# A change to a kernel

A Trainium2 kernel in Tile for eight cores. Each change is traced through the code before it is run; then its result is given, and at the end why.

## The inputs

From the reference program:

~~~python
D_MODEL = 1024
BATCH = 1
SEQ = 1024
DEPTH = 1
CHUNK = 64
HEAD_DIM = 64
A_HEADS = 4
A_LEFT_CHUNKS = 8
A_MAX_REL = 128
B_HEADS = 4
C_HEADS = 4
IDX_HEADS = 4
IDX_DIM = 64
TOPK_MAX = 256
N_BRANCH = 3
MIX_W = 256
D_FF = 2816
CONV_W = 3
Q_BLOCK = 128
ROPE_THETA = 10000.0
EPS = 1e-6
NEG = -1e30
COL_SIZES = (MIX_W, MIX_W, MIX_W,
             MIX_W, MIX_W, MIX_W, B_HEADS,
             MIX_W, HEAD_DIM, HEAD_DIM,
             IDX_HEADS * IDX_DIM, IDX_DIM, IDX_HEADS,
             N_BRANCH * D_MODEL)
N_IN = sum(COL_SIZES)
kernel_name = "hybrid_streaming_encoder"
_drawn_inputs = setup_float32
def setup_float32(seed: int = 0) -> dict:
    key = jax.random.key(0)
    ks = jax.random.split(key, 16)
    f32 = jnp.float32
    nrm = lambda k, shape, s: jax.random.normal(k, shape, f32) * s
    return {
        'x': nrm(ks[0], (BATCH, SEQ, D_MODEL), 1.0),
        'c': nrm(ks[1], (BATCH, D_MODEL), 1.0),
        'w_ada': nrm(ks[2], (DEPTH, D_MODEL, 6 * D_MODEL), D_MODEL ** -0.5),
        'b_ada': nrm(ks[3], (DEPTH, 6 * D_MODEL), 0.01),
        'norm_g': 1.0 + nrm(ks[4], (DEPTH, 4, D_MODEL), 0.05),
        'w_in': nrm(ks[5], (DEPTH, D_MODEL, N_IN), D_MODEL ** -0.5),
        'b_gate': nrm(ks[6], (DEPTH, N_BRANCH, D_MODEL), 0.01),
        'rel_table': nrm(ks[7], (DEPTH, A_HEADS, 2 * A_MAX_REL + 1), 0.2),
        'b_forget': jax.random.uniform(ks[8], (DEPTH, B_HEADS), f32, 1.0, 4.0),
        'w_branch': nrm(ks[9], (DEPTH, N_BRANCH, MIX_W, D_MODEL), MIX_W ** -0.5),
        'w_out': nrm(ks[10], (DEPTH, D_MODEL, D_MODEL), D_MODEL ** -0.5),
        'w_up': nrm(ks[11], (DEPTH, D_MODEL, 2 * D_FF), D_MODEL ** -0.5),
        'conv_w': nrm(ks[12], (DEPTH, CONV_W, D_FF), CONV_W ** -0.5),
        'conv_b': nrm(ks[13], (DEPTH, D_FF), 0.01),
        'w_down': nrm(ks[14], (DEPTH, D_FF, D_MODEL), D_FF ** -0.5),
    }
def setup_float32(seed=0):
    import zlib
    import numpy as np
    out = dict(_drawn_inputs(seed))
    spreads = {}
    factors = {'b_ada': 2.851, 'b_gate': 28.165, 'rel_table': 4.098, 'conv_b': 8.0}
    for name, (base, spread) in spreads.items():
        noise = np.random.default_rng([zlib.crc32(name.encode()), seed]).standard_normal(out[name].shape)
        drawn = base * np.exp(spread * noise) if base else spread * noise
        out[name] = __import__('jax').numpy.asarray(drawn.astype(out[name].dtype))
    for name, factor in factors.items():
        out[name] = (out[name] * factor).astype(out[name].dtype)
    return out
def setup_inputs():
    return {k: jnp.asarray(v).astype(jnp.bfloat16) for k, v in setup_float32(0).items()}
~~~

## The kernel

This version passes the check below. Parts that the changes do not touch are left out, as marked.

~~~python
import numpy as np
import ml_dtypes
from concourse import mybir
import concourse.bass as bass
BF = mybir.dt.bfloat16
F16 = mybir.dt.float16
F32 = mybir.dt.float32
AL = mybir.AluOpType
AF = mybir.ActivationFunctionType
AX = mybir.AxisListType
G8 = [list(range(8))]
NEG = -1e30
# ... lines 13 to 15 left out
def _consts():
    bf = ml_dtypes.bfloat16
    ident = np.eye(128, dtype=np.float32)
    anti = ident[::-1].copy()
    cb = np.concatenate([ident, anti, np.ones((128, 128), np.float32)], 1).astype(bf)
    tri = np.triu(np.ones((128, 128), np.float32))
    pw = np.tile((2.0 ** -np.arange(0, 32)).astype(np.float32)[None], (128, 1))
    cf = np.concatenate([tri - 1.0, np.ones((128, 128), np.float32), pw], 1).astype(np.float32)
    q = np.arange(128)[:, None]
    bm = np.zeros((2, 128, 2, 1024), np.float32)
    for dl in range(8):
        k = np.arange(128)[None]
        a = np.zeros((128, 128), np.float32)
        if dl == 0:
            a[(q < 64) & (k >= 64)] = NEG
        if dl == 4:
            a[(q >= 64) & (k < 64)] = NEG
        if dl > 4:
            a[:] = NEG
        b = np.zeros((128, 128), np.float32)
        if dl == 0:
            b[k > q] = NEG
        for w, m in ((0, a), (1, b)):
            bm[w, :, 0, (7 - dl) * 128:(8 - dl) * 128] = m
            bm[w, :, 1, dl * 128:(dl + 1) * 128] = m.T
    pos = np.arange(1024, dtype=np.float32)
    inv = (10000.0 ** (-np.arange(0, 64, 2, dtype=np.float32) / 64)).astype(np.float32)
    ang = np.tile((pos[:, None] * inv[None]).T, (4, 1))
    rot = np.zeros((128, 128), np.float32)
    for h in range(2):
# ... lines 46 to 53 stand in the diff
        fl[c, :, 0] = float(c < 4)
        fl[c, :, 1] = float(c >= 4)
        if c >= 4:
            fl[c, :, 4 + c - 4] = 1.0
# ... lines 58 to 71 stand in the diff
    dscr = nc.dram_tensor("d_scr", [512], BF)
    pid = nc.sync.partition_id()
    isb = pid // 4
    colh = pid * 64 + isb * 512
    x_d = ins["x"][0]
    win = ins["w_in"][0].rearrange("(k p) n -> p k n", p=128)
    wad = ins["w_ada"][0].rearrange("(k p) n -> p k n", p=128)
    wup = ins["w_up"][0].rearrange("(k p) n -> p k n", p=128)
    wdn = ins["w_down"][0].rearrange("(k p) n -> p k n", p=128)
    wbr = ins["w_branch"][0].rearrange("b (k p) n -> p (b k) n", p=128)
    wou = ins["w_out"][0].rearrange("(k p) n -> p k n", p=128)
    def pool(fn, **kw):
        cm = fn(**kw)
# ... lines 85 to 91 stand in the diff
        return ZP.tile(shape, dt, name=name, tag=name, offset=int(kb * 1024))
    cPS, PS = pool(tc.psum_pool, name="psb", bufs=2)
    cPB, PB = pool(tc.psum_pool, name="pss", bufs=4)
    def big(dt=F32, n=1024):
        return PS.tile([128, n], dt, name="big")
    def sml(dt=F32, n=512):
        return PB.tile([128, n], dt, name="sml")
    mm = nc.tensor.matmul
    V = nc.vector
    S = nc.scalar
# ... lines 102 to 104 left out
    def ld(out, src, nbytes, win_=1 << 20):
        d = nc.sync.dma_start(out=out, in_=src)
        acc = 0
        for i_, b_ in reversed(issued):
            acc += b_
            if acc >= win_:
                tc.add_manual_dep(d.ins, i_.name, SYNC, reason="pace")
                break
        issued.append((d.ins, nbytes))
        return d
    cMS = tc.manual_schedule()
    cMS.__enter__()
    MB = 1 << 20
    cb = T([128, 384], BF, "cb")
    P1 = T([88, 128], BF, "P1")
    ld(P1[32:40, :], ins["c"][0].rearrange("(k p) -> k p", p=128), 2048)
    ld(P1[0:32, :], ins["norm_g"][0].rearrange("a (k p) -> (a k) p", p=128), 8192)
    ld(P1[40:88, :], ins["b_ada"][0].rearrange("(k p) -> k p", p=128), 12288)
    ld(cb[:], cb_d[:, :], 98304)
    ident = cb[:, 0:128]
    anti = cb[:, 128:256]
    onesb = cb[:, 256:384]
    wa1 = Z(32, [128, 8, 256], BF, "wa1")
    ld(wa1[:], wad[:, :, bass.ds(pid * 256, 256)], MB // 2)
    xo = T([128, 1024], BF, "xo")
# ... lines 130 to 162 stand in the diff
    S.activation(out=dum[:, 0:1], in_=mhalf[:, 0:1], func=AF.Tanh)
    P1T = T([128, 88], F32, "P1T")
    p = sml(BF, 1024)
    nc.tensor.transpose(p[:, 0:88], P1[:], ident[0:88, 0:88])
    V.tensor_copy(out=P1T[:], in_=p[:, 0:88])
    ngT, cT, baT = P1T[:, 0:32], P1T[:, 32:40], P1T[:, 40:88]
    cth = T([128, 8], F32, "cth")
    S.activation(out=cth[:], in_=cT, func=AF.Tanh, scale=0.5)
    cact = T([128, 8], BF, "cact")
    ch = T([128, 8], F32, "ch")
    V.tensor_scalar(out=ch[:], in0=cT, scalar1=0.5, scalar2=None, op0=AL.mult)
    V.scalar_tensor_tensor(out=cact[:], in0=cth[:], scalar=1.0, in1=ch[:], op0=AL.add, op1=AL.mult)
    m1 = T([128, 2], F32, "m1")
    p = sml()
    for f in range(2):
        for k in range(8):
            mm(p[:, f:f + 1], lhsT=wa1[:, k, f * 128:f * 128 + 128], rhs=cact[:, k:k + 1], start=k == 0, stop=k == 7)
    V.tensor_copy(out=m1[:], in_=p[:, 0:2])
    def gather(dst, srcap, pat="R p f -> S p R f", kind="repeat"):
        with tc.collective(replica_groups=G8, shared_outs=[dst], sems=1) as cc:
            (rv,) = cc.sems
            n = cc.remote_dma_broadcast_einops(dst, srcap, remote_sem=rv, **{kind: pat})
            cc.wait_inc(rv, n, acquire=[dst])
    def rstd(out, src, n):
        V.tensor_scalar(out=out, in0=src, scalar1=1.0 / 1024, scalar2=1e-6, op0=AL.mult, op1=AL.add)
# ... lines 188 to 194 left out
    with tc.collective(replica_groups=G8, shared_outs=[M1[:]], sems=1) as cc:
        n_ = cc.remote_dma_broadcast_einops(M1[:], m1[:], remote_sem=cc.sems[0], repeat="R p f -> S p R f")
        S.activation(out=jq[:], in_=xo[:], func=AF.Square, accum_out=s0[:, 0:1])
        rstd(s0[:, 1:2], s0[:, 0:1], 1)
        V.tensor_scalar(out=xn[:], in0=xo[:], scalar1=s0[:, 1:2], scalar2=None, op0=AL.mult)
        cc.wait_inc(cc.sems[0], n_, acquire=[M1[:]])
    M1f = M1[:].rearrange("p r f -> p (r f)")
    V.tensor_tensor(out=b1[:], in0=M1f[:, 0:8], in1=baT[:, 0:8], op=AL.add)
    V.tensor_tensor(out=a1[:], in0=M1f[:, 8:16], in1=baT[:, 8:16], op=AL.add)
    V.scalar_tensor_tensor(out=a1[:], in0=a1[:], scalar=1.0, in1=ngT[:, 0:8], op0=AL.add, op1=AL.mult)
    hTo = T([128, 8, 128], BF, "hTo")
    hTh = [Z(16, [128, 8, 512], BF, "hTh0"), Z(24, [128, 8, 512], BF, "hTh1")]
    for q4 in range(4):
        p = sml(BF, 1024)
        for e in range(2):
            k = q4 * 2 + e
            nc.tensor.transpose(p[:, e * 128:e * 128 + 128], xn[:, k * 128:k * 128 + 128], ident)
        for e in range(2):
            k = q4 * 2 + e
            if q4 % 2 == 0:
# ... lines 215 to 268 stand in the diff
    ld(dscr[0:256].rearrange("(a f) -> a f", a=1), drow[:], 0)
# ... lines 270 to 344 stand in the diff
    mb = T([128, 2], BF, "mb")
    sc = Z(77, [128, 1024], BF, "sc")
    ck = Z(79, [128, 1024], BF, "ck")
    gt = Z(81, [128, 1024], BF, "gt")
# ... lines 349 to 351 left out
    for n in range(2):
        sl = slice(n * 512, n * 512 + 512)
        p = sml()
        for h in range(4):
            mm(p[:], lhsT=dw[:, h, :], rhs=rl[:, h, sl], start=h == 0, stop=h == 3)
        S.activation(out=ck[:, sl], in_=p[:], func=AF.Copy)
        V.tensor_reduce(out=st[:, n:n + 1], in_=ck[:, sl], axis=AX.X, op=AL.max, apply_absolute_value=True)
        if n == 0:
            V.tensor_tensor(out=sc[:, sl], in0=ck[:, sl], in1=adm[:, sl], op=AL.add)
    V.tensor_tensor(out=st[:, 2:3], in0=st[:, 0:1], in1=st[:, 1:2], op=AL.max)
    V.tensor_scalar(out=mb[:, 0:1], in0=st[:, 2:3], scalar1=1.02, scalar2=1e-30, op0=AL.mult, op1=AL.add)
    V.tensor_tensor(out=W[:], in0=pw2, in1=mb[:, 0:1].to_broadcast([128, 32]), op=AL.mult)
    V.tensor_tensor(out=sc[:, sl], in0=ck[:, sl], in1=adm[:, sl], op=AL.add)
    BM, BMT = bm[:, 0:1024], bm[:, 1024:2048]
    tz = T([128, 256], BF, "tz")
    tz2 = T([128, 256], BF, "tz2")
    bff = T([128, 4], F32, "bff")
    f1 = T([128, 8, 4], F32, "f1")
# ... lines 370 to 372 left out
    pf = T([128, 8], F32, "pf")
    ncum = T([128, 8], F32, "ncum")
    c3 = T([128, 3, 8], BF, "c3")
    maxf = T([128, 8], F32, "maxf")
# ... lines 377 to 383 stand in the diff
            mm(p[:], lhsT=wqk[:, k, :], rhs=hT(k, n * 4, 4), start=k == 0, stop=k == 7)
        S.activation(out=qTa[0:64, n * 512:n * 512 + 512], in_=p[0:64, :], func=AF.Copy, scale=0.125)
        S.activation(out=kTa[0:64, n * 512:n * 512 + 512], in_=p[64:128, :], func=AF.Copy)
    def forget1():
        g.tensor_copy(out=bff[:], in_=bfo[:])
        g.tensor_tensor(out=f1[:], in0=fb[:], in1=bff[:].rearrange("p (a f) -> p a f", a=1).to_broadcast([128, 8, 4]), op=AL.add)
        g.tensor_tensor(out=f1[:], in0=f1[:], in1=fl[:, 4:8].rearrange("p (a f) -> p a f", a=1).to_broadcast([128, 8, 4]), op=AL.mult)
        g.tensor_tensor(out=f1[:, :, 0:2], in0=f1[:, :, 0:2], in1=f1[:, :, 2:4], op=AL.add)
        g.tensor_tensor(out=fo[:], in0=f1[:, :, 0], in1=f1[:, :, 1], op=AL.add)
        S.activation(out=fa[:], in_=fo[:], func=AF.Abs)
        S.activation(out=fa[:], in_=fa[:], func=AF.Exp, scale=-1.0)
        S.activation(out=fa[:], in_=fa[:], func=AF.Ln, bias=1.0)
        g.tensor_scalar(out=lf[:], in0=fo[:], scalar1=0.0, scalar2=None, op0=AL.min)
        g.tensor_tensor(out=lf[:], in0=lf[:], in1=fa[:], op=AL.subtract)
        g.tensor_scalar(out=lf[:], in0=lf[:], scalar1=fl[:, 1:2], scalar2=-1.0, op0=AL.mult, op1=AL.mult)
    def forget2a():
        V.tensor_tensor_scan(out=pf[:], data0=onesb[:, 0:1].to_broadcast([128, 8]), data1=lf[:], initial=0.0, op0=AL.mult, op1=AL.add)
    def forget2():
        p = sml()
        mm(p[:, 0:8], lhsT=tri, rhs=lf[:], start=True, stop=False)
        mm(p[:, 0:8], lhsT=onesf, rhs=pf[:], start=False, stop=True)
        S.activation(out=ncum[:], in_=p[:, 0:8], func=AF.Copy)
        for c in range(3):
            g.tensor_copy(out=c3[:, c, :], in_=ncum[:])
            if c < 2:
                g.tensor_tensor(out=ncum[:], in0=ncum[:], in1=c3[:, c, :], op=AL.subtract)
    def forget3():
        for n in range(2):
            p = sml()
            for t in range(4):
                mm(p[96:99, t * 128:t * 128 + 128], lhsT=c3[:, :, n * 4 + t], rhs=ident, start=True, stop=True, tile_position=(0, 96))
            S.activation(out=kTa[96:99, n * 512:n * 512 + 512], in_=p[96:99, :], func=AF.Copy)
    def bias1():
        p = sml()
        mm(p[:, 0:256], lhsT=anti, rhs=F[:], start=True, stop=True)
        S.activation(out=tz[:], in_=p[:, 0:256], func=AF.Copy, scale=fl[:, 0:1])
        g.tensor_tensor(out=BMT[:, 0:256], in0=BMT[:, 0:256], in1=tz[:], op=AL.add)
    def bias2():
        p = sml(BF, 1024)
        for dl in range(2):
            nc.tensor.transpose(p[:, (1 - dl) * 128:(2 - dl) * 128], tz[:, dl * 128:dl * 128 + 128], ident)
        S.activation(out=tz2[:], in_=p[:, 0:256], func=AF.Copy)
        g.tensor_tensor(out=BM[:, 768:1024], in0=BM[:, 768:1024], in1=tz2[:], op=AL.add)
    def pass1(i):
        w = (i + 1) * 128
        p = big()
        for n in range(0, w, 512):
            e = min(w, n + 512)
            o = (7 - i) * 128
            mm(p[:, n:e], lhsT=ident, rhs=BM[:, o + n:o + e], start=True, stop=False)
            mm(p[:, n:e], lhsT=qTa[:, i * 128:i * 128 + 128], rhs=kTa[:, n:e], start=False, stop=True)
        S.activation(out=abs_[i % 4][:, 0:w], in_=p[:, 0:w], func=AF.Copy)
    def pmax(i):
        w = (i + 1) * 128
        V.tensor_scalar(out=jab[:, 0:w], in0=abs_[i % 4][:, 0:w], scalar1=1.0, scalar2=None, op0=AL.mult, op1=AL.max, accum_out=maxf[:, i:i + 1])
    def negrow(n):
        sl = slice(n * 4, n * 4 + 4)
        V.tensor_scalar(out=negm[:, sl], in0=maxf[:, sl], scalar1=-1.0, scalar2=None, op0=AL.mult)
        p = sml()
        for i in range(4):
            mm(p[64:65, i * 128:i * 128 + 128], lhsT=negm[:, n * 4 + i:n * 4 + i + 1], rhs=ident, start=True, stop=True, tile_position=(0, 64))
        S.activation(out=qTa[64:65, n * 512:n * 512 + 512], in_=p[64:65, :], func=AF.Copy)
    PT = {}
    PTO = [64 * 1024]
    def pass2(j):
        w = (8 - j) * 128
        p = big()
        for n in range(0, w, 512):
            e = min(w, n + 512)
            mm(p[:, n:e], lhsT=ident, rhs=BMT[:, n:e], start=True, stop=False)
            mm(p[:, n:e], lhsT=kTa[:, j * 128:j * 128 + 128], rhs=qTa[:, j * 128 + n:j * 128 + e], start=False, stop=True)
        pt = Z(PTO[0] / 1024, [128, w], BF, "PT%d" % j)
# ... lines 456 to 473 stand in the diff
        for f in range(4):
            for k in range(8):
                mm(p[:, f:f + 1], lhsT=wa2[:, k, f * 128:f * 128 + 128], rhs=cact[:, k:k + 1], start=k == 0, stop=k == 7)
        S.activation(out=m2[:], in_=p[:, 0:4], func=AF.Copy)
    def wbload():
        w = Z(136, [128, 6, 1024], BF, "wb")
        for k in range(0, 6, 2):
# ... lines 481 to 487 stand in the diff
    tt = T([128, NIT + 2], F32, "tt")
    dd = T([128, NIT + 2], F32, "dd")
    cn = T([128, NIT + 2], F32, "cn")
    V.memset(tt[:, 0:1], 0.0)
# ... lines 492 to 494 left out
    def abpv():
        for hf in range(2):
            p = sml()
            pv = p[:, 0:260].rearrange("p (i d) -> p i d", i=4)
# ... lines 499 to 505 stand in the diff
        if i == 0:
            forget1()
# ... lines 508 to 517 stand in the diff
            forget3()
            for q_ in range(4):
                pass1(q_)
        elif i == 6:
# ... lines 522 to 525 left out
        elif i == 7:
            pmax(2)
            pmax(3)
            pass1(6)
# ... lines 530 to 535 stand in the diff
            pmax(5)
        elif i == 9:
# ... lines 538 to 544 stand in the diff
        elif i == 10:
            pass2(3)
    for i in range(NIT):
        V.tensor_scalar(out=ck[:], in0=sc[:], scalar1=tt[:, i:i + 1], scalar2=None, op0=AL.is_ge, op1=AL.add, accum_out=cn[:, i:i + 1])
        V.tensor_scalar(out=dd[:, i:i + 1], in0=cn[:, i:i + 1], scalar1=255.5, scalar2=W[:, i:i + 1], op0=AL.is_ge, op1=AL.mult)
        V.scalar_tensor_tensor(out=tt[:, i + 1:i + 2], in0=dd[:, i:i + 1], scalar=W[:, i + 1:i + 2], in1=tt[:, i:i + 1], op0=AL.subtract, op1=AL.add)
        fill(i)
    wb, wo = late["wb"], late["wo"]
    lohi = T([128, 4], F32, "lohi")
    V.tensor_tensor(out=lohi[:, 0:1], in0=tt[:, NIT:NIT + 1], in1=W[:, NIT:NIT + 1], op=AL.subtract)
    V.tensor_tensor(out=lohi[:, 1:2], in0=tt[:, NIT:NIT + 1], in1=W[:, NIT:NIT + 1], op=AL.add)
    V.tensor_scalar(out=ck[:], in0=sc[:], scalar1=lohi[:, 0:1], scalar2=None, op0=AL.is_ge)
    S.activation(out=ms[:], in_=ck[:], func=AF.Copy, scale=-NEG, bias=NEG)
    pass2(4)
# ... lines 559 to 568 stand in the diff
    pre = Z(44, [128, 1024], F32, "pre")
    V.tensor_tensor_scan(out=pre[:], data0=onesb[:, 0:1].to_broadcast([128, 1024]), data1=eq[:], initial=0.0, op0=AL.mult, op1=AL.add)
    V.tensor_scalar(out=gt[:], in0=pre[:], scalar1=lohi[:, 3:4], scalar2=NEG, op0=AL.is_gt, op1=AL.mult)
    V.tensor_tensor(out=eq[:], in0=eq[:], in1=gt[:], op=AL.mult)
    V.tensor_tensor(out=ms[:], in0=eq[:], in1=ms[:], op=AL.add)
    for hf in range(2):
        pv = pvs[hf]
        V.reciprocal(out=rc[:, hf * 4:hf * 4 + 4], in_=pv[:, :, 64])
        V.tensor_tensor(out=yab[:, hf * 4:hf * 4 + 4, :], in0=pv[:, :, 0:64], in1=rc[:, hf * 4:hf * 4 + 4].rearrange("p (i a) -> p i a", a=1).to_broadcast([128, 4, 64]), op=AL.mult)
# ... lines 578 to 580 left out
    yc = T([128, 4, 64], BF, "yc")
    pcs = [Z(104 + 2 * h, [128, 1024], BF, "pc%d" % h) for h in range(4)]
    pts = [Z(112 + 2 * h, [128, 1024], BF, "ptc%d" % h) for h in range(4)]
    gather(ya2[:], yab[:], "R p S f -> S p R f", "rearrange")
# ... lines 585 to 591 stand in the diff
    def ctr(h):
        p = sml(BF, 1024)
        for j in range(8):
            nc.tensor.transpose(p[:, j * 128:j * 128 + 128], pcs[h][:, j * 128:j * 128 + 128], ident)
        if h == 2:
            S.activation(out=pts[h][:], in_=p[:], func=AF.Copy)
        else:
            V.tensor_copy(out=pts[h][:], in_=p[:])
    yT = T([128, 6, 128], BF, "yT")
    def cpv(hp):
        p = sml()
        pv = p[:, 0:130].rearrange("p (i d) -> p i d", i=2)
# ... lines 604 to 610 stand in the diff
        p = sml(BF, 1024)
        nc.tensor.transpose(p[:, 0:128], yc[:, hp * 2:hp * 2 + 2, :].rearrange("p h d -> p (h d)"), ident)
        V.tensor_copy(out=yT[:, 4 + hp, :], in_=p[:, 0:128])
    prs = T([128, 8, 128], BF, "prs")
    ysb = [T([128, 512], BF, "ysb0"), T([128, 512], BF, "ysb1")]
    pt_ = T([128, 512], BF, "pt_")
    def bprod(b, half):
        p = sml()
        for f in range(4):
            d = half * 4 + f
            for k in range(2):
                mm(p[:, f * 128:f * 128 + 128], lhsT=wb[:, b * 2 + k, d * 128:d * 128 + 128], rhs=yT[:, b * 2 + k, :], start=k == 0, stop=k == 1)
        return p
    def abranch(half):
        pv = prs[:, half * 4:half * 4 + 4, :].rearrange("p f s -> p (f s)")
        for b in range(2):
            p = bprod(b, half)
            tgv = tg[:, b * 8 + half * 4:b * 8 + half * 4 + 4, :].rearrange("p f s -> p (f s)")
            S.activation(out=ysb[b][:], in_=p[:], func=AF.Copy)
            g.tensor_tensor(out=pv if b == 0 else pt_[:], in0=tgv, in1=ysb[b][:], op=AL.mult)
# ... lines 631 to 638 stand in the diff
        nc.tensor.transpose(p[:, k * 128:k * 128 + 128], yf[:, k * 128:k * 128 + 128], ident)
    S.activation(out=yT[:, 0:4, :].rearrange("p k s -> p (k s)"), in_=p[:, 0:512], func=AF.Copy)
    catt(2)
    ctr(0)
    abranch(0)
    catt(3)
# ... lines 645 to 656 stand in the diff
    M2f = M2[:].rearrange("p r f -> p (r f)")
    mod2 = T([128, 32], F32, "mod2")
    g.tensor_tensor(out=mod2[:], in0=M2f, in1=baT[:, 16:48], op=AL.add)
    G12 = T([128, 16], BF, "G12")
    g.tensor_tensor(out=G12[:, 0:8], in0=mod2[:, 0:8], in1=ngT[:, 8:16], op=AL.mult)
    g.tensor_scalar(out=G12[:, 0:8], in0=G12[:, 0:8], scalar1=0.5, scalar2=None, op0=AL.mult)
    g.tensor_tensor(out=G12[:, 8:16], in0=mod2[:, 24:32], in1=ngT[:, 24:32], op=AL.mult)
    a2 = T([128, 8], F32, "a2")
    g.tensor_tensor(out=a2[:], in0=mod2[:, 16:24], in1=ngT[:, 16:24], op=AL.mult)
    g.tensor_tensor(out=a2[:], in0=a2[:], in1=ngT[:, 16:24], op=AL.add)
# ... lines 667 to 669 left out
    def gbc(w):
        p = big()
        for k in range(8):
            mm(p[:, k * 128:k * 128 + 128], lhsT=G12[:, w * 8 + k:w * 8 + k + 1].to_broadcast([128, 128]), rhs=ident, start=True, stop=True)
        S.activation(out=Gb[:, w, :], in_=p[:], func=AF.Copy)
    p = sml(BF, 1024)
    nc.tensor.transpose(p[:, 0:88], P2[:], ident[0:88, 0:88])
    S.activation(out=P2T[:], in_=p[:, 0:88], func=AF.Copy)
    cyt(1)
    S.activation(out=dum[:, 1:2], in_=mhalf[:, 0:1], func=AF.Gelu_apprx_tanh)
    mT = T([128, 8, 128], BF, "mT")
    for half in range(2):
# ... lines 682 to 688 stand in the diff
    pys = []
    for n in range(2):
        p = sml()
        for k in range(8):
# ... lines 693 to 699 stand in the diff
    def rs(col):
        V.tensor_scalar(out=s2[:, col + 2:col + 3], in0=s2[:, col:col + 1], scalar1=s2[:, col + 1:col + 2], scalar2=1e-6, op0=AL.add, op1=AL.add)
        g.tensor_tensor(out=s2[:, col + 2:col + 3], in0=s2[:, col + 2:col + 3], in1=mhalf[:, 0:1], op=AL.pow)
        return s2[:, col + 2:col + 3]
    def norm2(pys, scale, w):
        S.activation(out=jq[:, hs_[0]], in_=pys[0][:], func=AF.Square, scale=scale, accum_out=s2[:, 0:1])
        S.activation(out=jq[:, hs_[1]], in_=pys[1][:], func=AF.Square, scale=scale, accum_out=s2[:, 1:2])
        V.tensor_tensor(out=yG[:, hs_[0]], in0=pys[0][:], in1=Gb[:, w, hs_[0]], op=AL.mult)
        r = rs(0)
        V.tensor_tensor(out=yG[:, hs_[1]], in0=pys[1][:], in1=Gb[:, w, hs_[1]], op=AL.mult)
        return r
    wp = big()
    for i in range(19):
        mm(wp[:, 0:512], lhsT=mT[:, i % 8, :], rhs=wo[:, i % 8, 0:512], start=i == 0, stop=i == 18)
    r = norm2(pys, 0.5 / 32, 0)
    for n in range(2):
        V.scalar_tensor_tensor(out=x1[:, hs_[n]], in0=yG[:, hs_[n]], scalar=r, in1=xo[:, hs_[n]], op0=AL.mult, op1=AL.add)
        S.activation(out=jq[:, hs_[n]], in_=x1[:, hs_[n]], func=AF.Square, scale=1.0 / 32, accum_out=s2[:, 4 + n:5 + n])
    r2 = rs(4)
    V.tensor_scalar(out=x1b[:, hs_[0]], in0=x1[:, hs_[0]], scalar1=r2, scalar2=None, op0=AL.mult)
    S.activation(out=x1b[:, hs_[1]], in_=x1[:, hs_[1]], func=AF.Copy, scale=r2)
    h2T = T([128, 8, 130], BF, "h2T")
    for k0, k1 in ((0, 4), (4, 7), (7, 8)):
        p = sml(BF, 1024)
        for k in range(k0, k1):
            nc.tensor.transpose(p[:, (k - k0) * 128:(k - k0) * 128 + 128], x1b[:, k * 128:k * 128 + 128], ident)
        for k in range(k0, k1):
            pk = p[:, (k - k0) * 128:(k - k0) * 128 + 128]
            if k0 == 4:
                S.activation(out=h2T[:, k, 2:130], in_=pk, func=AF.Identity, scale=a2[:, k:k + 1], bias=b2[:, k:k + 1])
            else:
                V.tensor_scalar(out=h2T[:, k, 2:130], in0=pk, scalar1=a2[:, k:k + 1], scalar2=b2[:, k:k + 1], op0=AL.mult, op1=AL.add)
    hl = T([128, 16], BF, "hl")
    V.tensor_copy(out=hl[:].rearrange("p (k c) -> p k c", c=2), in_=h2T[:, :, 128:130])
    hall = T([128, 8, 16], BF, "hall")
    gather(hall[:], hl[:])
    gT = T([128, 22, 128], BF, "gT")
# ... lines 737 to 741 left out
        for c0, cw in fcols:
# ... lines 743 to 754 left out
    for c0, cw in fcols:
# ... lines 756 to 761 left out
        S.activation(out=gT[:, c0 // 128:c0 // 128 + nf, :].rearrange("p f s -> p (f s)"), in_=p[:, 0:cw], func=AF.Copy)
    cbT = P2T[:, 0:22]
    cwT = P2T[:, 22:88].rearrange("p (j f) -> p j f", j=3)
    hm = T([128, 8, 16], F32, "hm")
    V.tensor_tensor(out=hm[:], in0=hall[:], in1=fl[:, 8:16].rearrange("p (r a) -> p r a", a=1).to_broadcast([128, 8, 16]), op=AL.mult)
    hs = T([128, 16], F32, "hs")
    V.tensor_reduce(out=hs[:], in_=hm[:].rearrange("p r f -> p f r"), axis=AX.X, op=AL.add)
    V.tensor_copy(out=h2T[:, :, 0:2], in_=hs[:].rearrange("p (k c) -> p k c", c=2))
    pys = [PS.tile([128, 512], F32, name="py_") for n in range(2)]
    cvs = {}
    def wdown(fs, ns=(0, 1)):
# ... lines 773 to 775 left out
    def gelu(ci, eng):
        c0, cw = fcols[ci]
        nf = cw // 128
        gl = Z(142 + (ci % 2), [128, 4, 128], BF, "gl%d" % ci)
        S.activation(out=gl[:, 0:nf, :], in_=cvs[ci][:, 0:nf, :], func=AF.Gelu_apprx_tanh)
        eng.tensor_tensor(out=uT[:, c0 // 128:c0 // 128 + nf, :], in0=gl[:, 0:nf, :], in1=gT[:, c0 // 128:c0 // 128 + nf, :], op=AL.mult)
    for ci, (c0, cw) in enumerate(fcols):
# ... lines 783 to 806 left out
    yG = Z(144, [128, 1024], F32, "yG2")
# ... lines 808 to 814 left out
        V.scalar_tensor_tensor(out=yo[:], in0=yG[:, hs_[n]], scalar=r, in1=x1[:, hs_[n]], op0=AL.mult, op1=AL.add)
        yos.append(yo)
    with tc.collective(replica_groups=G8, shared_outs=[fin[:]], sems=2) as cc:
        ns = [cc.remote_dma_broadcast_einops(fin[:, n, :, :], yos[n][:], remote_sem=cc.sems[n], repeat="R p f -> S p R f") for n in range(2)]
        for n in range(2):
            cc.wait_inc(cc.sems[n], ns[n], acquire=[fin[:, n, :, :]])
# ... lines 821 to 824 left out
~~~

## The check

Each version is built for the chip and then run in the instruction-level simulator with its race detector on. The run must end, and the outputs must be finite and agree with the reference within bounds. A version can fail by a data race, a semaphore race, a deadlock, NaN or inf, wrong values, a read of memory that it has not written, or a refusal by the build. The simulator fills memory that was never written with NaN and refuses most reads of bytes that still belong to an earlier tile. Tile gives a tile its slot at its first write; tiles of one tag take their slots in the order in which the code first writes them, while other ready work may be reordered; a deadlock over slots is found when the kernel is built.

## Change 1, to the kernel above

~~~diff
--- before.py
+++ after.py
@@ -46,8 +46,7 @@
         for i in range(32):
             rot[h * 64 + 32 + i, h * 64 + i] = -1.0
             rot[h * 64 + i, h * 64 + 32 + i] = 1.0
-    cs = np.concatenate([np.cos(ang), np.sin(ang), rot], 1).astype(np.float16)
-    cso = np.stack([np.concatenate([np.cos(ang)[:, c * 128:c * 128 + 128], np.sin(ang)[:, c * 128:c * 128 + 128]], 1) for c in range(8)]).astype(np.float16)
+    cso = np.stack([np.concatenate([np.cos(ang)[:, c * 128:c * 128 + 128], np.sin(ang)[:, c * 128:c * 128 + 128], rot], 1) for c in range(8)]).astype(np.float16)
     fl = np.zeros((8, 128, 16), np.float32)
     adm = np.zeros((8, 128, 1024), np.float32)
     for c in range(8):
@@ -58,14 +57,13 @@
         if c > 0:
             fl[c, :, 8 + c - 1] = 1.0
         adm[c] = np.where((np.arange(1024) // 64)[None] > ((c * 128 + np.arange(128)) // 64)[:, None], NEG, 0.0)
-    return cb, cf, bm.reshape(2, 128, 2048).astype(bf), cs, cso, fl, adm.astype(bf)
+    return cb, cf, bm.reshape(2, 128, 2048).astype(bf), cso, fl, adm.astype(bf)
 def kernel(tc, ins, outs):
     nc = tc.nc
-    cb_n, cf_n, bm_n, cs_n, cso_n, fl_n, adm_n = _consts()
+    cb_n, cf_n, bm_n, cso_n, fl_n, adm_n = _consts()
     cb_d = nc.inline_tensor(cb_n, name="c_bf")
     cf_d = nc.inline_tensor(cf_n, name="c_f")
     bm_d = nc.inline_tensor(bm_n, name="c_bm")
-    cs_d = nc.inline_tensor(cs_n, name="c_cs")
     cso_d = nc.inline_tensor(cso_n, name="c_cso")
     fl_d = nc.inline_tensor(fl_n, name="c_fl")
     adm_d = nc.inline_tensor(adm_n, name="c_adm")
@@ -85,7 +83,7 @@
         return cm, cm.__enter__()
     cP, P = pool(tc.sbuf_pool, name="per", bufs=1)
     cZ, ZP = pool(tc.sbuf_pool, name="zone", bufs=1)
-    TAGS = {"kiT": "a2k", "mT": "a2k", "x1b": "a2k", "kcT": "b2k", "h2T": "b2k", "yo0": "ysb0", "yo1": "ysb1", "gT": "tg", "hm": "tz", "F": "tz2", "yc": "tz2"}
+    TAGS = {"mT": "a2k", "x1b": "a2k", "yo0": "ysb0", "yo1": "ysb1", "gT": "tg", "hm": "tz", "F": "tz2", "yc": "tz2"}
     def T(shape, dt, name):
         return P.tile(shape, dt, name=name, tag=TAGS.get(name, name))
     def Z(kb, shape, dt, name):
@@ -130,33 +128,60 @@
     ld(xo[:], x_d[bass.ds(pid * 128, 128), :], MB // 4)
     relr = T([1, 257], BF, "relr")
     ld(relr[:], ins["rel_table"][0][bass.ds(pid % 4, 1), :], 514)
+    cso = Z(141, [128, 384], F16, "cso")
     wC = Z(44, [128, 8, 712], BF, "wC")
     for k in range(0, 8, 2):
         ld(wC[:, k:k + 2, :], win[:, k:k + 2, 1536:2248], 364544, 1500000)
+    ld(cso[:], cso_d[bass.ds(pid, 1), :, :].rearrange("a p f -> (a p) f"), 98304, MB)
+    rotm = cso[:, 256:384]
     bfo = T([128, 4], BF, "bfo")
     ld(bfo[:], ins["b_forget"][0:1, :].to_broadcast([128, 4]), 1024)
-    bg = T([6, 512], BF, "bg")
-    ld(bg[:], ins["b_gate"][0].rearrange("b (h d) -> (b h) d", h=2), 6144)
+    bg3 = T([3, 128], BF, "bg3")
+    ld(bg3[:], ins["b_gate"][0].flatten()[bass.ds(pid * 384, 384)].rearrange("(a f) -> a f", a=3), 768)
     P2 = T([88, 128], BF, "P2")
     ld(P2[0:22, :], ins["conv_b"][0].rearrange("(k p) -> k p", p=128), 5632)
     ld(P2[22:88, :], ins["conv_w"][0].rearrange("a (k p) -> (a k) p", p=128), 16896)
     fl = T([128, 16], F32, "fl")
     ld(fl[:], fl_d[bass.ds(pid, 1), :, :].rearrange("a p f -> (a p) f"), 8192)
-    cso = Z(141, [128, 256], F16, "cso")
-    ld(cso[:], cso_d[bass.ds(pid, 1), :, :].rearrange("a p f -> (a p) f"), 65536, MB // 2)
-    cs = Z(136, [128, 2176], F16, "cs")
-    ld(cs[:], cs_d[:, :], 557056, 700000)
-    cosT, sinT, rotm = cs[:, 0:1024], cs[:, 1024:2048], cs[:, 2048:2176]
     wqk = Z(142, [128, 8, 128], BF, "wqk")
-    ws = Z(144, [128, 8, 132], BF, "ws")
-    ld(ws[:, :, 0:64], win[:, :, bass.ds(colh + 512, 64)], MB // 4)
+    ws = Z(144, [128, 8, 64], BF, "ws")
     ld(wqk[:, :, 0:64], win[:, :, bass.ds(colh, 64)], MB // 4)
     ld(wqk[:, :, 64:128], win[:, :, bass.ds(colh + 256, 64)], MB // 4)
+    ld(ws[:], win[:, :, bass.ds(colh + 512, 64)], MB // 4)
     adm = T([128, 1024], BF, "adm")
     ld(adm[:], adm_d[bass.ds(pid, 1), :, :].rearrange("a p f -> (a p) f"), MB // 4)
     cf = T([128, 288], F32, "cf")
     ld(cf[:], cf_d[:, :], 147456)
     tri, onesf, pw2 = cf[:, 0:128], cf[:, 128:256], cf[:, 256:288]
+    qcT = T([128, 4, 128], BF, "qcT")
+    qiT = T([64, 4, 128], BF, "qiT")
+    kvo = T([128, 256], BF, "kvo")
+    kvall = Z(88, [128, 8, 256], BF, "kvall")
+    kcT = kvall[64:128, :, 0:128]
+    kiT = kvall[0:64, :, 0:128]
+    fb = kvall[:, :, 194:202].bitcast(F32)
+    zk = Z(8, [128, 128], F16, "zk")
+    tk1 = Z(9, [128, 128], F16, "tk1")
+    tk2 = Z(10, [128, 128], F16, "tk2")
+    wi = T([128, 4], F32, "wi")
+    zq = Z(4, [128, 512], F16, "zq")
+    dw = T([128, 4, 128], BF, "dw")
+    tq1 = Z(5, [128, 512], F16, "tq1")
+    tq2 = Z(6, [128, 512], F16, "tq2")
+    qTa = Z(60, [128, 1024], BF, "qTa")
+    kTa = Z(62, [128, 1024], BF, "kTa")
+    vh = T([128, 8, 65], BF, "vh")
+    drow = T([1, 256], BF, "drow")
+    d32 = T([1, 2], F32, "d32")
+    drz = T([1, 256], BF, "drz")
+    F = T([128, 256], BF, "F")
+    V.memset(drz[:], 0.0)
+    V.memset(kvo[:, 192:256], 1.0)
+    g.memset(qTa[64:96, :], 0.0)
+    g.memset(qTa[96:128, :], 1.0)
+    g.memset(kTa[64:128, :], 0.0)
+    g.memset(kTa[64:65, :], 1.0)
+    g.memset(vh[:, :, 64:65], 1.0)
     mhalf = T([128, 8], F32, "mhalf")
     V.memset(mhalf[:], -0.5)
     dum = T([128, 2], F32, "dum")
@@ -215,54 +240,61 @@
                 S.activation(out=hTo[:, k, :], in_=p[:, e * 128:e * 128 + 128], func=AF.Identity, scale=a1[:, k:k + 1], bias=b1[:, k:k + 1])
             else:
                 V.tensor_scalar(out=hTo[:, k, :], in0=p[:, e * 128:e * 128 + 128], scalar1=a1[:, k:k + 1], scalar2=b1[:, k:k + 1], op0=AL.mult, op1=AL.add)
-    wk2 = Z(2, [128, 8, 128], BF, "wk2")
-    qcT = T([64, 4, 128], BF, "qcT")
-    qiT = T([64, 4, 128], BF, "qiT")
-    kcT = T([64, 1024], BF, "kcT")
-    kiT = T([64, 1024], BF, "kiT")
-    wi = T([128, 4], F32, "wi")
-    zq = Z(4, [128, 512], F16, "zq")
-    dw = T([128, 4, 128], BF, "dw")
-    tq1 = Z(5, [128, 512], F16, "tq1")
-    tq2 = Z(6, [128, 512], F16, "tq2")
-    qTa = Z(60, [128, 1024], BF, "qTa")
-    kTa = Z(62, [128, 1024], BF, "kTa")
-    vv = T([128, 8, 2, 65], BF, "vv")
-    drow = T([1, 256], BF, "drow")
-    d32 = T([1, 2], F32, "d32")
-    drz = T([1, 256], BF, "drz")
-    F = T([128, 256], BF, "F")
+    def qrope():
+        V.tensor_tensor(out=v4(tq1[:]), in0=v4(zq[:]), in1=b4(cso[:, 0:128]), op=AL.mult)
+        p = sml()
+        mm(p[:], lhsT=rotm, rhs=zq[:], start=True, stop=True)
+        V.tensor_tensor(out=v4(tq2[:]), in0=v4(p[:]), in1=b4(cso[:, 128:256]), op=AL.mult)
+        for w, dst in ((0, qiT), (1, qcT)):
+            for hf in range(2):
+                dv = dst[w * 64:w * 64 + 64].rearrange("p (g e) s -> p g e s", e=2)[:, :, hf, :]
+                sl = slice(hf * 64, hf * 64 + 64)
+                V.tensor_tensor(out=dv, in0=v4(tq1[:])[sl, w * 2:w * 2 + 2, :], in1=v4(tq2[:])[sl, w * 2:w * 2 + 2, :], op=AL.add)
     b4 = lambda a: a.rearrange("p (g s) -> p g s", g=1).to_broadcast([128, 4, 128])
     v4 = lambda a: a.rearrange("p (g s) -> p g s", g=4)
-    with tc.collective(replica_groups=G8, shared_outs=[hTh[0][:], hTh[1][:]], sems=2) as cc:
-        ns = [cc.remote_dma_broadcast_einops(hTh[hf][:], hTo[:, hf * 4:hf * 4 + 4, :].rearrange("p k s -> p (k s)"), remote_sem=cc.sems[hf], repeat="R p f -> S p R f") for hf in range(2)]
-        V.memset(drz[:], 0.0)
+    with tc.collective(replica_groups=G8, shared_outs=[hTh[0][:], hTh[1][:], kvall[:]], sems=3) as cc:
+        def hsend(hf):
+            return cc.remote_dma_broadcast_einops(hTh[hf][:], hTo[:, hf * 4:hf * 4 + 4, :].rearrange("p k s -> p (k s)"), remote_sem=cc.sems[hf], repeat="R p f -> S p R f")
+        ns = [hsend(0)]
+        p = sml()
+        pk_ = p[:, 0:128]
+        p2_ = sml()
+        for k in range(8):
+            mm(pk_[0:64, :], lhsT=wC[:, k, 644:708], rhs=hTo[:, k, :], start=k == 0, stop=k == 7, tile_position=(0, 0))
+        for k in range(8):
+            mm(pk_[64:128, :], lhsT=wC[:, k, 260:324], rhs=hTo[:, k, :], start=k == 0, stop=k == 7, tile_position=(0, 64))
+        for k in range(8):
+            mm(p2_[:, 0:64], lhsT=hTo[:, k, :], rhs=wC[:, k, 324:388], start=k == 0, stop=k == 7)
+        for c0 in (0, 708):
+            o_ = 64 if c0 == 0 else 68
+            for k in range(8):
+                mm(p2_[:, o_:o_ + 4], lhsT=hTo[:, k, :], rhs=wC[:, k, c0:c0 + 4], start=k == 0, stop=k == 7)
+        S.activation(out=zk[:], in_=pk_, func=AF.Copy)
+        p = sml()
+        mm(p[:, 0:128], lhsT=rotm, rhs=zk[:], start=True, stop=True)
+        V.tensor_tensor(out=tk1[:], in0=zk[:], in1=cso[:, 0:128], op=AL.mult)
+        S.activation(out=kvo[:, 128:192], in_=p2_[:, 0:64], func=AF.Copy)
+        S.activation(out=kvo[:, 194:202].bitcast(F32), in_=p2_[:, 64:68], func=AF.Copy)
+        S.activation(out=wi[:], in_=p2_[:, 68:72], func=AF.Copy, scale=1.0 / 32)
+        V.tensor_tensor(out=tk2[:], in0=p[:, 0:128], in1=cso[:, 128:256], op=AL.mult)
+        V.tensor_tensor(out=kvo[:, 0:128], in0=tk1[:], in1=tk2[:], op=AL.add)
+        nkv = cc.remote_dma_broadcast_einops(kvall[:], kvo[:], remote_sem=cc.sems[2], repeat="R p f -> S p R f")
+        ns.append(hsend(1))
         V.tensor_copy(out=d32[:, 0:1], in_=relr[:, 256:257])
         V.tensor_scalar(out=drow[:, 0:256], in0=relr[:, 1:257], scalar1=d32[:, 0:1], scalar2=None, op0=AL.subtract)
-        V.tensor_copy(out=wk2[:, :, 0:64], in_=wC[:, :, 644:708])
-        V.tensor_copy(out=wk2[:, :, 64:128], in_=wC[:, :, 260:324])
-        g.memset(qTa[64:96, :], 0.0)
-        g.memset(qTa[96:128, :], 1.0)
-        g.memset(kTa[64:128, :], 0.0)
-        g.memset(kTa[64:65, :], 1.0)
-        g.memset(vv[:, :, :, 64:65], 1.0)
         p = sml()
         for gi, c0 in ((0, 388), (1, 516), (2, 4), (3, 132)):
             for k in range(8):
                 mm(p[:, gi * 128:gi * 128 + 128], lhsT=wC[:, k, c0:c0 + 128], rhs=hTo[:, k, :], start=k == 0, stop=k == 7)
         S.activation(out=zq[:, 0:256], in_=p[:, 0:256], func=AF.Copy)
         S.activation(out=zq[:, 256:512], in_=p[:, 256:512], func=AF.Copy, scale=0.125)
-        p = sml()
-        for k in range(8):
-            mm(p[:, 0:4], lhsT=hTo[:, k, :], rhs=wC[:, k, 708:712], start=k == 0, stop=k == 7)
-        S.activation(out=wi[:], in_=p[:, 0:4], func=AF.Copy, scale=1.0 / 32)
         for h in range(4):
             V.tensor_scalar(out=dw[:, h, :], in0=ident, scalar1=wi[:, h:h + 1], scalar2=None, op0=AL.mult)
-        V.tensor_copy(out=ws[:, :, 64:128], in_=wC[:, :, 324:388])
-        V.tensor_copy(out=ws[:, :, 128:132], in_=wC[:, :, 0:4])
+        qrope()
         p = sml()
         for i in range(14):
             mm(p[:], lhsT=hTo[:, i % 8, :], rhs=wC[:, i % 8, 4:516], start=i == 0, stop=i == 13)
+        cc.wait_inc(cc.sems[2], nkv, acquire=[kvall[:]])
         for hf in range(2):
             cc.wait_inc(cc.sems[hf], ns[hf], acquire=[hTh[hf][:]])
     ld(dscr[256:512].rearrange("(a f) -> a f", a=1), drz[:], 0)
@@ -270,75 +302,32 @@
     ld(F[:], bass.AP(tensor=dscr, offset=0, ap=[[1, 128], [1, 256]]), 65536)
     bm = Z(56, [128, 2048], BF, "bm")
     ld(bm[:], bm_d[bass.ds(isb, 1), :, :].rearrange("a p f -> (a p) f"), MB // 2)
-    wg = []
-    for n in range(6):
-        w = Z(88 + n * 8, [128, 8, 512], BF, "wg%d" % n)
-        for k in range(0, 8, 4):
-            ld(w[:, k:k + 4, :], win[:, k:k + 4, 2248 + n * 512:2248 + n * 512 + 512], MB // 2)
-        wg.append(w)
+    wgl = Z(98, [128, 8, 384], BF, "wgl")
+    for k in range(0, 8, 4):
+        ld(wgl[:, k:k + 4, :], win[:, k:k + 4, bass.ds(pid * 384 + 2248, 384)], 393216)
     wa2 = Z(36, [128, 8, 512], BF, "wa2")
     for k in range(0, 8, 4):
         ld(wa2[:, k:k + 4, :], wad[:, k:k + 4, bass.ds(pid * 512 + 2048, 512)], MB // 2)
     hv = [t_[:].rearrange("p r (k s) -> p r k s", k=4) for t_ in hTh]
     def hT(k, r0, nr):
         return hv[k // 4][:, r0:r0 + nr, k % 4, :]
-    zk = Z(8, [128, 1024], F16, "zk")
-    tk1 = Z(10, [128, 1024], F16, "tk1")
-    tk2 = Z(12, [128, 1024], F16, "tk2")
-    fb = T([128, 8, 4], F32, "fb")
-    def kproj(n):
-        sl = slice(n * 512, n * 512 + 512)
-        p = sml()
-        for k in range(8):
-            mm(p[:], lhsT=wk2[:, k, :], rhs=hT(k, n * 4, 4), start=k == 0, stop=k == 7)
-        S.activation(out=zk[:, sl], in_=p[:], func=AF.Copy)
-        V.tensor_tensor(out=tk1[:, sl], in0=zk[:, sl], in1=cosT[:, sl], op=AL.mult)
-    def krope(n):
-        sl = slice(n * 512, n * 512 + 512)
-        p = sml()
-        mm(p[:], lhsT=rotm, rhs=zk[:, sl], start=True, stop=True)
-        V.tensor_tensor(out=tk2[:, sl], in0=p[:], in1=sinT[:, sl], op=AL.mult)
-        V.tensor_tensor(out=kiT[:, sl], in0=tk1[0:64, sl], in1=tk2[0:64, sl], op=AL.add)
-    def kcadd():
-        g.tensor_tensor(out=kcT[:], in0=tk1[64:128, :], in1=tk2[64:128, :], op=AL.add)
     def vproj(t):
         p = sml()
-        for e in range(2):
+        for e in range(4):
             for k in range(8):
-                mm(p[:, e * 132:e * 132 + 132], lhsT=hT(k, t + e, 1)[:, 0, :], rhs=ws[:, k, :], start=k == 0, stop=k == 7)
-        pv = p[:, 0:264].rearrange("p (e f) -> p e f", e=2)
-        S.activation(out=vv[:, t:t + 2, :, 0:64], in_=pv[:, :, 0:128].rearrange("p e (a d) -> p e a d", a=2), func=AF.Copy)
-        S.activation(out=fb[:, t:t + 2, :], in_=pv[:, :, 128:132], func=AF.Copy)
-    def qrope():
-        V.tensor_tensor(out=v4(tq1[:]), in0=v4(zq[:]), in1=b4(cso[:, 0:128]), op=AL.mult)
-        p = sml()
-        mm(p[:], lhsT=rotm, rhs=zq[:], start=True, stop=True)
-        V.tensor_tensor(out=v4(tq2[:]), in0=v4(p[:]), in1=b4(cso[:, 128:256]), op=AL.mult)
-        for w, dst in ((0, qiT), (1, qcT)):
-            for hf in range(2):
-                dv = dst[:].rearrange("p (g e) s -> p g e s", e=2)[:, :, hf, :]
-                sl = slice(hf * 64, hf * 64 + 64)
-                V.tensor_tensor(out=dv, in0=v4(tq1[:])[sl, w * 2:w * 2 + 2, :], in1=v4(tq2[:])[sl, w * 2:w * 2 + 2, :], op=AL.add)
-    kproj(0)
-    qrope()
-    kproj(1)
-    krope(0)
-    vproj(0)
-    krope(1)
-    vproj(2)
-    vproj(4)
+                mm(p[:, e * 64:e * 64 + 64], lhsT=hT(k, t + e, 1)[:, 0, :], rhs=ws[:, k, :], start=k == 0, stop=k == 7)
+        S.activation(out=vh[:, t:t + 4, 0:64], in_=p[:, 0:256].rearrange("p (e f) -> p e f", e=4), func=AF.Copy)
     rl = Z(0, [128, 4, 1024], BF, "rl")
     def idx(h):
         p = big()
         for n in range(2):
-            mm(p[:, n * 512:n * 512 + 512], lhsT=qiT[:, h, :], rhs=kiT[:, n * 512:n * 512 + 512], start=True, stop=True)
+            mm(p[:, n * 512:n * 512 + 512], lhsT=qiT[:, h, :], rhs=kiT[:, n * 4:n * 4 + 4, :], start=True, stop=True)
         if h % 2 == 0:
             S.activation(out=rl[:, h, :], in_=p[:], func=AF.Relu)
         else:
             V.tensor_scalar(out=rl[:, h, :], in0=p[:], scalar1=0.0, scalar2=None, op0=AL.max)
     idx(0)
     idx(1)
-    vproj(6)
     idx(2)
     idx(3)
     st = T([128, 4], F32, "st")
@@ -377,7 +366,10 @@
     negm = T([128, 8], BF, "negm")
     abs_ = [Z(o_, [128, 1024], BF, "abs%d" % i_) for i_, o_ in enumerate((73, 75, 50, 52))]
     jab = Z(48, [128, 1024], BF, "jab")
-    tg = T([128, 24, 128], BF, "tg")
+    tg8 = T([128, 8, 384], BF, "tg")
+    tg = tg8[:].rearrange("p r (f s) -> p (r f) s", f=3)
+    tgl = Z(92, [128, 8, 384], BF, "tgl")
+    bgT = T([128, 3], F32, "bgT")
     def qkproj(n):
         p = sml()
         for k in range(8):
@@ -456,18 +448,18 @@
         PTO[0] += w * 2
         S.activation(out=pt[:], in_=p[:, 0:w], func=AF.Exp)
         PT[j] = pt
-    def gates(n):
-        w = wg[n]
-        p = sml()
-        for f in range(4):
-            o = p[:, f * 128:f * 128 + 128]
-            mm(o, lhsT=bg[0:6, f * 128:f * 128 + 128], rhs=ident[0:6, n:n + 1].to_broadcast([6, 128]), start=True, stop=False)
+    def gates(fc):
+        for n in range(2):
+            p = sml()
             for k in range(8):
-                mm(o, lhsT=w[:, k, f * 128:f * 128 + 128], rhs=hTo[:, k, :], start=False, stop=k == 7)
-        S.activation(out=tg[:, n * 4:n * 4 + 4, :].rearrange("p f s -> p (f s)"), in_=p[:], func=AF.Tanh, scale=0.5)
-    def gates1(n):
-        tv = tg[:, n * 4:n * 4 + 4, :].rearrange("p f s -> p (f s)")
-        g.tensor_scalar(out=tv, in0=tv, scalar1=1.0, scalar2=None, op0=AL.add)
+                mm(p[:], lhsT=wgl[:, k, fc * 128:fc * 128 + 128], rhs=hT(k, n * 4, 4), start=k == 0, stop=k == 7)
+            tv = tgl[:, n * 4:n * 4 + 4, fc * 128:fc * 128 + 128]
+            S.activation(out=tv, in_=p[:].rearrange("p (s f) -> p s f", s=4), func=AF.Tanh, scale=0.5, bias=bgT[:, fc:fc + 1])
+            g.tensor_scalar(out=tv, in0=tv, scalar1=1.0, scalar2=None, op0=AL.add)
+    def gbias():
+        p = sml(BF, 1024)
+        nc.tensor.transpose(p[:, 0:3], bg3[0:3, :], ident[0:3, 0:3])
+        S.activation(out=bgT[:], in_=p[:, 0:3], func=AF.Copy, scale=0.5)
     m2 = T([128, 4], F32, "m2")
     def m2mm():
         p = sml()
@@ -481,7 +473,7 @@
             ld(w[:, k:k + 2, :], wbr[:, k:k + 2, :], MB // 2)
         return w
     def woload():
-        w = Z(88, [128, 8, 1024], BF, "wo")
+        w = Z(120, [128, 8, 1024], BF, "wo")
         for k in range(0, 8, 2):
             ld(w[:, k:k + 2, :], wou[:, k:k + 2, :], MB // 2)
         return w
@@ -499,7 +491,7 @@
             for i in range(4):
                 I = hf * 4 + i
                 for j in range(I + 1):
-                    mm(pv[:, i, :], lhsT=PT[j][:, (I - j) * 128:(I - j) * 128 + 128], rhs=vv[:, j, 0, :], start=j == 0, stop=j == I)
+                    mm(pv[:, i, :], lhsT=PT[j][:, (I - j) * 128:(I - j) * 128 + 128], rhs=vh[:, j, :], start=j == 0, stop=j == I)
             pvs.append(pv)
     late = {}
     def fill(i):
@@ -508,10 +500,12 @@
             qkproj(0)
             qkproj(1)
             bias1()
+            gbias()
+            vproj(0)
+            vproj(4)
         elif i == 1:
             forget2a()
             forget2()
-            kcadd()
             gates(0)
             bias2()
             late["wb"] = wbload()
@@ -530,6 +524,7 @@
             pass1(7)
             negrow(0)
             gates(1)
+            gates(2)
             late["wo"] = woload()
         elif i == 8:
             pmax(4)
@@ -538,7 +533,6 @@
             pmax(6)
             pmax(7)
             negrow(1)
-            gates1(0)
             pass2(0)
             pass2(1)
             pass2(2)
@@ -559,10 +553,8 @@
     pass2(5)
     pass2(6)
     pass2(7)
-    gates(2)
-    gates1(1)
     abpv()
-    gates1(2)
+    gather(tg8[:], tgl[:], "R p S f -> S p R f", "rearrange")
     V.tensor_scalar(out=gt[:], in0=sc[:], scalar1=lohi[:, 1:2], scalar2=None, op0=AL.is_ge, op1=AL.add, accum_out=lohi[:, 2:3])
     V.tensor_tensor(out=eq[:], in0=ck[:], in1=gt[:], op=AL.subtract)
     V.tensor_scalar(out=lohi[:, 3:4], in0=lohi[:, 2:3], scalar1=-1.0, scalar2=256.5, op0=AL.mult, op1=AL.add)
@@ -585,7 +577,7 @@
     def catt(h):
         p = big()
         for n in range(2):
-            mm(p[:, n * 512:n * 512 + 512], lhsT=qcT[:, h, :], rhs=kcT[:, n * 512:n * 512 + 512], start=True, stop=False)
+            mm(p[:, n * 512:n * 512 + 512], lhsT=qcT[64:128, h, :], rhs=kcT[:, n * 4:n * 4 + 4, :], start=True, stop=False)
             mm(p[:, n * 512:n * 512 + 512], lhsT=ident, rhs=ms[:, n * 512:n * 512 + 512], start=False, stop=True)
         V.tensor_reduce(out=nm[:, h:h + 1], in_=p[:], axis=AX.X, op=AL.max, negate=True)
         S.activation(out=pcs[h][:], in_=p[:], func=AF.Exp, bias=nm[:, h:h + 1])
@@ -604,7 +596,7 @@
         for e in range(2):
             h = hp * 2 + e
             for j in range(8):
-                mm(pv[:, e, :], lhsT=pts[h][:, j * 128:j * 128 + 128], rhs=vv[:, j, 1, :], start=j == 0, stop=j == 7)
+                mm(pv[:, e, :], lhsT=pts[h][:, j * 128:j * 128 + 128], rhs=kvall[:, j, 128:193], start=j == 0, stop=j == 7)
         V.reciprocal(out=rcc[:, hp * 2:hp * 2 + 2], in_=pv[:, :, 64])
         V.tensor_tensor(out=yc[:, hp * 2:hp * 2 + 2, :], in0=pv[:, :, 0:64], in1=rcc[:, hp * 2:hp * 2 + 2].rearrange("p (i a) -> p i a", a=1).to_broadcast([128, 2, 64]), op=AL.mult)
     def cyt(hp):
@@ -631,8 +623,6 @@
         g.tensor_tensor(out=pv, in0=pv, in1=pt_[:], op=AL.add)
     catt(0)
     catt(1)
-    gates(3)
-    gates1(3)
     p = sml(BF, 1024)
     yf = ya2[:].rearrange("p h d -> p (h d)")
     for k in range(4):
@@ -645,12 +635,10 @@
     ctr(1)
     abranch(1)
     cpv(0)
-    gates(4)
     ctr(2)
     m2mm()
     ctr(3)
     cyt(0)
-    gates(5)
     cpv(1)
     M2 = T([128, 8, 4], F32, "M2")
     gather(M2[:], m2[:])
@@ -682,7 +670,7 @@
         p = bprod(2, half)
         tgv = tg[:, 16 + half * 4:20 + half * 4, :].rearrange("p f s -> p (f s)")
         mv = mT[:, half * 4:half * 4 + 4, :].rearrange("p f s -> p (f s)")
-        V.scalar_tensor_tensor(out=mv, in0=tgv, scalar=1.0, in1=p[:], op0=AL.add, op1=AL.mult)
+        V.tensor_tensor(out=mv, in0=tgv, in1=p[:], op=AL.mult)
         V.tensor_tensor(out=mv, in0=mv, in1=prs[:, half * 4:half * 4 + 4, :].rearrange("p f s -> p (f s)"), op=AL.add)
     gbc(0)
     gbc(1)
@@ -693,7 +681,7 @@
             mm(p[:], lhsT=mT[:, k, :], rhs=wo[:, k, n * 512:n * 512 + 512], start=k == 0, stop=k == 7)
         pys.append(p)
     s2 = T([128, 8], F32, "s2")
-    yG = Z(120, [128, 1024], F32, "yG")
+    yG = Z(104, [128, 1024], F32, "yG")
     x1 = T([128, 1024], F32, "x1")
     x1b = T([128, 1024], BF, "x1b")
     hs_ = [slice(0, 512), slice(512, 1024)]
~~~

### Trace

1. Hunks in order.
- `_consts` and `kernel`: `cs` goes, `rot` joins `cso`, now [8,128,384].
- `TAGS`: drops `kiT`, `kcT`, `h2T`.
- Loads: `cso` at zone 141 comes earlier; `bg3` replaces `bg`; `ws` shrinks to 64 columns. New tiles are `kvo`, `kvall` at 88, small `zk`/`tk1`/`tk2`, `vh`. The memsets move up.
- Collective: three semaphores. Each core projects its own keys, values and forget inputs and broadcasts them as `kvall`.
- `wgl` at 98 replaces six `wg` tiles; `kproj`, `krope`, `kcadd` and half of `vproj` go.
- Gates: three feature tiles per core over all tokens into `tgl` at 92, then exchanged into `tg8`.
- `wo` moves to 120 and `yG` to 104; the reads in `idx`, `catt`, `cpv`, `abpv`, `bprod(2)` follow.

2. Layout of `kvo`. Columns 0:128 come from `tk1`+`tk2`, with features on partitions: `pk_[0:64]` uses `wC[:, k, 644:708]` (index key) and `pk_[64:128]` uses `wC[:, k, 260:324]` (C key), the same columns that `wk2` held. Columns 128:192 take `p2_[:, 0:64]` from `wC` 324:388, formerly `ws` 64:128, with tokens on partitions. Columns 194:202, bitcast, hold four fp32 forget inputs from `wC` 0:4. Byte 388 is a multiple of 4, and the row pitch of 512 bytes keeps every R aligned. Column 192 keeps 1.0 from `V.memset(kvo[:, 192:256], 1.0)`, so all 256 sent columns are written.

3. Are the reads at those indices? `cpv` reads `kvall[:, j, 128:193]`: 64 values and a one, a [128,65] operand. `fb` is [128,8,4], as `forget1` expects. `kiT[:, n*4:n*4+4, :]` is [64,4,128] against a 512-column output, the form that `rhs=hT(k, n * 4, 4)` already takes. For n=1 it covers ranks 4 to 7, tokens 512 to 1023, in order.

4. PSUM in the collective. `pk_[0:64]` and `pk_[64:128]` are one bank but different quadrants, each with K=128 and an explicit column tile. The Trainium skill's PSUM page says `first_mm` clears a bank only over the quadrants written, so the second group leaves the first alone. In `p2_`, columns 0:64, 64:68 and 68:72 are three groups one after another. Each is finished before the next `start`, which clears bits and not data. The three reads of `p2_` follow all three groups.

5. RoPE. `zk` has 128 own tokens, and `cso` carries cos and sin for chunk `pid`, with `rotm = cso[:, 256:384]`. Both matmul operands are F16, and `tk2` reads only one operand from PSUM. `qrope` is defined before `b4` and `v4`, but is called after both lambdas exist. For w=1 the output is `qcT[64:128]`; both inputs share slice `sl`, so their start quadrants agree.

6. `catt`: is a contraction on partitions 64 to 127 legal? `qcT[64:128, h, :]` and `kcT`, which is `kvall[64:128, :, 0:128]`, both start at 64, so they share the row group. The TensorE page gives 64 as a legal start and says that the tile position must match the operands' start. No explicit `tile_position` is written here, so the builder must derive row 64; the printed lines do not show that. The output begins at partition 0 with 128 columns. The identity matmul into the same bank has K=128, not another row tile of the same mode. The skill's measured collision is between row tiles of one tiling mode, so that finding does not cover this pair, and matmuls complete in program order.

7. Waits. `ns` gets `hsend(0)`, then `hsend(1)` after the `kvall` broadcast. Semaphore 2 serves only `nkv`; 0 and 1 serve the halves. `acquire=[kvall[:]]` comes before `idx(0)`, and each half of `hTh` is still acquired. No printed line reads `kvall` or `hTh` inside the collective. Each semaphore has one kind of increment and one wait.

8. Gates by hand. `wgl` takes columns `pid * 384 + 2248`; for pid 7 that ends at 4936+384 = 5320, which is N_IN. For fc=0, n=0, `p` is [feature, 512 tokens] and `tv` is `tgl[:, 0:4, 0:128]`; the last trip, fc=2 n=1, fills `tgl[:, 4:8, 256:384]`. All 8×384 columns are written before the gather.

The pattern `"R p S f -> S p R f"` sends chunk S to core S, and tile R·3+f of `tg` is global gate tile 0 to 23. `b * 8 + half * 4` indexes that.

The bias: `bg3` has 384 entries as [3,128], and `gbias` runs in `fill(0)`, before `gates(0)`. It scales by 0.5, matching tanh(0.5x + 0.5b).

The +1 is now in every tile. `bprod(2)` loses its own, and `abranch` multiplies as before.

9. The transpose into `p[:, 0:3]` has an odd bf16 count. The PSUM page warns that an odd count zeroes the half-word after the last element. That is column 3, which nobody reads; columns 0 to 2 keep their addresses.

10. Zone ranges. `kvall` 88–92, `tgl` 92–98, `wgl` 98–104 (8·384·2 = 6144 bytes each for the last two), `pcs` 104–112, `pts` 112–120, `wo` 120–136, `wb` 136–148. `wb` covers `cso`, `wqk` and `ws`, whose last reads are `qrope`, `qkproj` and `vproj` in `fill(0)`; `wbload` is in `fill(1)`. `rl` 0–8 covers `zq`, `tq1`, `tq2` after `qrope`. `wC` ends at 55.125, below `bm` at 56. `hTh` at 16–32 is now read until `gates(2)` in `fill(7)`; no printed tile lies there.

11. `yG` at 104 covers `pcs[0]` and `pcs[1]`. Their last readers, `ctr(0)` and `ctr(1)`, come long before `norm2`. At 120 it would have met `wo`, which the `wp` matmuls read. The places of the feed-forward weights are left out, so whether one loaded earlier sits on 104–108 cannot be told from the page.

12. The early memsets of `qTa` and `kTa` at 60–64 now precede `jq` and `xn`, whose allocation lines are left out. No printed tile uses 60–64 before them. The `vh` ones are at column 64, and `vproj(0)` and `vproj(4)` fill 0:64 for t 0 to 7, before `abpv`.

13. Slots. `F`, `tz2`, `yc` share a tag and are written in that order; `F` is last read in `bias1`, `tz2` first written in `bias2`. `tg8` comes before `gT`, and `mT` before `x1b`. Four `sml` buffers: the collective holds `pk_`, `p2_` and one rotation, each with readers that do not await a later slot. `abpv` holds two, and the new gather between it and the reciprocals takes none. The per pool shrinks: `vv` halves, `bg` and `fb` go, and `kvo` adds 512 bytes.

14. Weighing. No printed line gives a fault. The riskiest new access is `catt`'s row-64 contraction on `kvall`, closed by both operands starting at 64 and by `acquire=[kvall[:]]`. Doubt remains over its unstated tile position, `flatten()` on the DRAM operand, and unseen zone tiles near 104 and 60. The forecast is that the version should pass; a slot deadlock or a build refusal would be the next most likely result.

Verdict before the run: it passes the check (chance of passing: 73 in 100).

### Result

The version produced NaN or inf.

~~~text
concourse.bass_interp.WorkerFailure: Worker process crashed during simulation: 2 (exit code 1), 4 (exit code 1)
Worker 2 raised bass_rust.NonfiniteError: kvo_149 has 2 nan elements, 0.006103515625%
(The other workers' errors are in this exception's `raised`, and on stderr.)
~~~

## Why change 1 failed

Another version passed the same check. Against the failing version:

~~~diff
--- before.py
+++ after.py
@@ -159,7 +159,8 @@
     kvall = Z(88, [128, 8, 256], BF, "kvall")
     kcT = kvall[64:128, :, 0:128]
     kiT = kvall[0:64, :, 0:128]
-    fb = kvall[:, :, 194:202].bitcast(F32)
+    fbh, fbl = kvall[:, :, 194:198], kvall[:, :, 198:202]
+    fb32 = T([128, 4], F32, "fb32")
     zk = Z(8, [128, 128], F16, "zk")
     tk1 = Z(9, [128, 128], F16, "tk1")
     tk2 = Z(10, [128, 128], F16, "tk2")
@@ -274,7 +275,9 @@
         mm(p[:, 0:128], lhsT=rotm, rhs=zk[:], start=True, stop=True)
         V.tensor_tensor(out=tk1[:], in0=zk[:], in1=cso[:, 0:128], op=AL.mult)
         S.activation(out=kvo[:, 128:192], in_=p2_[:, 0:64], func=AF.Copy)
-        S.activation(out=kvo[:, 194:202].bitcast(F32), in_=p2_[:, 64:68], func=AF.Copy)
+        S.activation(out=fb32[:], in_=p2_[:, 64:68], func=AF.Copy)
+        g.tensor_copy(out=kvo[:, 194:198], in_=fb32[:])
+        g.tensor_tensor(out=kvo[:, 198:202], in0=fb32[:], in1=kvo[:, 194:198], op=AL.subtract)
         S.activation(out=wi[:], in_=p2_[:, 68:72], func=AF.Copy, scale=1.0 / 32)
         V.tensor_tensor(out=tk2[:], in0=p[:, 0:128], in1=cso[:, 128:256], op=AL.mult)
         V.tensor_tensor(out=kvo[:, 0:128], in0=tk1[:], in1=tk2[:], op=AL.add)
@@ -378,7 +381,8 @@
         S.activation(out=kTa[0:64, n * 512:n * 512 + 512], in_=p[64:128, :], func=AF.Copy)
     def forget1():
         g.tensor_copy(out=bff[:], in_=bfo[:])
-        g.tensor_tensor(out=f1[:], in0=fb[:], in1=bff[:].rearrange("p (a f) -> p a f", a=1).to_broadcast([128, 8, 4]), op=AL.add)
+        g.tensor_tensor(out=f1[:], in0=fbh, in1=fbl, op=AL.add)
+        g.tensor_tensor(out=f1[:], in0=f1[:], in1=bff[:].rearrange("p (a f) -> p a f", a=1).to_broadcast([128, 8, 4]), op=AL.add)
         g.tensor_tensor(out=f1[:], in0=f1[:], in1=fl[:, 4:8].rearrange("p (a f) -> p a f", a=1).to_broadcast([128, 8, 4]), op=AL.mult)
         g.tensor_tensor(out=f1[:, :, 0:2], in0=f1[:, :, 0:2], in1=f1[:, :, 2:4], op=AL.add)
         g.tensor_tensor(out=fo[:], in0=f1[:, :, 0], in1=f1[:, :, 1], op=AL.add)
~~~

`kvo` is a BF tile, but `S.activation(out=kvo[:, 194:202].bitcast(F32), in_=p2_[:, 64:68], func=AF.Copy)` stores four fp32 forget inputs in eight of its bf16 columns. Each low half is the bottom 16 mantissa bits of a finite number. Read as bf16, it is NaN when its eight exponent bits are all ones and its seven mantissa bits are not all zero: 254 of 65536 patterns. The 128·4 = 512 low halves, if spread evenly over the patterns, give about 1.98 expected NaN. The message counts 2, and 2 of 128·256 = 32768 elements is its 0.006103515625%.

The read that raised it is likely the broadcast of `kvo[:]`, which takes the whole tile as bf16. The message names only the tile. What the message shows is that `kvo`, counted as 32768 bf16 elements, was refused for the 2 that are NaN.

Hunk 2 stores a bf16 value and its bf16 residual instead, both finite. Hunks 1 and 3 split the view and re-add the halves. This passes the check and gives up some low bits of precision.

The printed readers take `kvall` columns 0:128 and 128:193 as bf16 and 194:202 only as F32. The Trainium skill's DMA page calls the default descriptor operation a memcpy. On a chip the bits would arrive intact, and only the checker objects (not run).

The trace in hindsight. Step 2 went wrong. It took up "Columns 194:202, bitcast, hold four fp32 forget inputs", tested alignment and whether all 256 columns are written, and stopped. It never asked under which dtype each access sees those bytes. Step 3 repeated this for `fb`, closing on the shape [128,8,4].

The printed code held the answer. `kvo = T([128, 256], BF, "kvo")` and `cc.remote_dma_broadcast_einops(kvall[:], kvo[:], ...)` move the tile without a bitcast, so fp32 low halves pass as bf16 elements. The check fails a version for NaN or inf, and 512 near-random halves put about two NaN on each core. Step 14's "No printed line gives a fault" is therefore false, and its choice of `catt`'s row-64 contraction as the riskiest new access missed the bitcast store.

Step 7 rests on `acquire=[kvall[:]]` standing before `idx(0)` in the code. The wait executes nothing by default; it holds this core's later accesses of `kvall`. Its conclusion stands. The remaining doubts of step 14 (row-64 tile position, `flatten()`, the zone tiles) did not stop the passing version, which leaves those lines unchanged.

To carry over. When a change packs fp32 values by bitcast into a bf16 tile, check every transfer that reads the tile under its bf16 dtype: the low halves can look like NaN, and this simulator refuses them even if no compute reads them so.
